# A change to a kernel

A Trainium2 kernel in raw Bass. Each change is traced through the code before it is run; then its result is given, and at the end why.

## The inputs

From the reference program:

~~~python
D_MODEL = 2048
BATCH = 1
SEQ = 256
DEPTH = 1
DEC_BATCH = 8
DEC_SEQ = 1
PAST_LEN = 2048
PAGE_SIZE = 128
D_MIX = D_MODEL
D_HGRN = D_MIX // 2
HGRN_DK = 128
HGRN_DV = 128
HGRN_HEADS = D_HGRN // HGRN_DV
D_FORGET = HGRN_HEADS * HGRN_DK
D_POOL = D_MIX - D_HGRN
POOL_WINDOWS = (2, 4, 8, 16)
N_POOL = len(POOL_WINDOWS)
D_PG = D_POOL // N_POOL
POOL_BUF = max(POOL_WINDOWS) - 1
D_IN = 2 * D_FORGET + 2 * D_HGRN + D_POOL
D_FF = -(-(8 * D_MODEL) // (3 * 256)) * 256
PLE_DIM = 256
CHUNK = 16
EPS = 1e-6
kernel_name = "hymba_hgrn2_multiscale_pool_decoder"
_drawn_inputs = setup_inputs
def setup_inputs(seed: int = 0) -> dict:
    key = jax.random.key(seed)
    ks = jax.random.split(key, 20)
    f32 = jnp.float32
    def nrm(k, shape, scale):
        return jax.random.normal(k, shape, f32) * scale
    def gain(k, shape):
        return 1.0 + 0.02 * jax.random.normal(k, shape, f32)
    return {
        'x_prompt': nrm(ks[0], (BATCH, SEQ, D_MODEL), 1.0),
        'x_sample': nrm(ks[1], (DEC_BATCH, DEC_SEQ, D_MODEL), 1.0),
        'state_hgrn': nrm(ks[2], (DEPTH, DEC_BATCH, HGRN_HEADS, HGRN_DK, HGRN_DV), 0.5),
        'state_pool': nrm(ks[3], (DEPTH, DEC_BATCH, POOL_BUF, D_POOL), 1.0),
        'p_prompt': nrm(ks[4], (DEPTH, BATCH, SEQ, PLE_DIM), 1.0),
        'p_sample': nrm(ks[5], (DEPTH, DEC_BATCH, DEC_SEQ, PLE_DIM), 1.0),
        'g_mix': gain(ks[6], (DEPTH, D_MODEL)),
        'w_in': nrm(ks[7], (DEPTH, D_MODEL, D_IN), D_MODEL ** -0.5),
        'lb_logits': nrm(ks[8], (DEPTH, D_FORGET), 0.5),
        'g_head': gain(ks[9], (DEPTH, HGRN_DV)),
        'w_pool': nrm(ks[10], (DEPTH, N_POOL, D_PG, D_PG), D_PG ** -0.5),
        'pool_scale': gain(ks[11], (DEPTH, D_POOL)),
        'w_out': nrm(ks[12], (DEPTH, D_MIX, D_MODEL), D_MIX ** -0.5),
        'g_ffn': gain(ks[13], (DEPTH, D_MODEL)),
        'w_gate_up': nrm(ks[14], (DEPTH, D_MODEL, 2 * D_FF), D_MODEL ** -0.5),
        'w_down': nrm(ks[15], (DEPTH, D_FF, D_MODEL), D_FF ** -0.5),
        'w_ple': nrm(ks[16], (DEPTH, PLE_DIM, D_MODEL), PLE_DIM ** -0.5),
        'g_ple': gain(ks[17], (DEPTH, D_MODEL)),
        'w_ple_gate': nrm(ks[18], (DEPTH, D_MODEL, D_MODEL), D_MODEL ** -0.5),
        'g_final': gain(ks[19], (D_MODEL,)),
    }
def setup_inputs(seed=0):
    import zlib
    import numpy as np
    out = dict(_drawn_inputs(seed))
    spreads = {}
    factors = {'g_head': 7.106, 'pool_scale': 5.444, 'g_ffn': 4.746, 'g_ple': 7.438, 'g_final': 2.91}
    for name, (base, spread) in spreads.items():
        noise = np.random.default_rng([zlib.crc32(name.encode()), seed]).standard_normal(out[name].shape)
        drawn = base * np.exp(spread * noise) if base else spread * noise
        out[name] = __import__('jax').numpy.asarray(drawn.astype(out[name].dtype))
    for name, factor in factors.items():
        out[name] = (out[name] * factor).astype(out[name].dtype)
    return out
~~~

## The kernel

This version passes the check below. Parts that the changes do not touch are left out, as marked.

~~~python
from contextlib import ExitStack
import numpy as np
import concourse.bass as bass
from concourse import mybir
ALU = mybir.AluOpType
ACT = mybir.ActivationFunctionType
F32 = mybir.dt.float32
F16 = mybir.dt.float16
U8 = mybir.dt.uint8
P = 128
D = 2048
KT = D // P
SEQ = 256
NSAMP = 8
TOK = SEQ + NSAMP
HEADS = 8
# ... lines 17 to 26 left out
COLS = 512
BLOCK_KT = 2
TPG = COLS // P
RAW_SLOTS = 4
HL_SLOTS = 8
AHEAD = 4
# ... lines 33 to 50 left out
    def __init__(self, prev, groups, bpg, closed=False, vstep=None, after_pad=0, dmas=1,
                 narrow=False, by_block=False, tpg=TPG):
        self.dmas, self.narrow = dmas, narrow
        self.groups, self.bpg, self.closed, self.after_pad = groups, bpg, closed, after_pad
# ... lines 55 to 97 left out
for _ in range(OUT_GROUPS - 1):
# ... lines 99 to 101 left out
for _ in range(OUT_GROUPS):
# ... lines 103 to 106 left out
S_DOWN = Stage(S_FFN, D // 256, FT // 4, vstep=FT // 4 + 1, by_block=True, tpg=2)
S_GATE = Stage(S_DOWN, 4, 8, after_pad=1, narrow=True)
# ... lines 109 to 112 left out
IN_KIND = ("q", "f", "v", "q", "f", "v", "g", "g", "u", "u")
IN_HALF = (0, 0, 0, 1, 1, 1, 0, 1, 0, 1)
IN_GATED = (0, 1, 3, 4, 6, 7)
IN_BLOCKS = S_IN.b_end
# ... lines 117 to 123 left out
X_TURN_AT, X_LOAD_AT, PT_AT, CONST_AT = 42, 16, 16, 8
# ... lines 125 to 146 left out
JOBS = [("xs", "dve"), ("xq", "dve"), ("vec", "dve")]
JOBS += [(f"n1_{k}", "dve") for k in range(KT)]
for _b in range(MIX_END):
    if _b == PT_AT:
        JOBS += [(f"pt_{k}", "dve") for k in range(2)]
    for _c in range(QUADS):
# ... lines 153 to 159 left out
        elif _r == 16:
            JOBS += [(f"cr_{_c}", "dve")]
        elif _r in (18, 19):
            JOBS += [(f"ks_{2 * _c + _r - 18}", "dve")]
        elif _r in (20, 21):
            JOBS += [(f"o_{2 * _c + _r - 20}", "act")]
        elif _r == 22:
            JOBS += [(f"sf_{_c}", "act")]
    for _p in range(PAIRS):
        _r = _b - SAMPLE_AT[_p]
        if _r == 0:
            JOBS += [(f"kv_{_p}", "act")]
        elif _r in (2, 4):
            JOBS += [(f"ou_{_p}_{_r - 2 + j}", "dve") for j in range(2)]
        elif _r == 10:
            JOBS += [(f"os_{_p}", "dve")]
    if _b == BUF_AT:
        JOBS += [("sb", "dve")]
    if _b in U_LAST_AT:
        JOBS += [(f"ut_{U_LAST_AT.index(_b)}", "act")]
    if _b == OSS_AT:
        JOBS += [("oss", "dve")]
    if _b in O_MIX_AT:
# ... lines 183 to 191 stand in the diff
LATE_COLS, LAST_COLS = slice(P, TOK), slice(0, P)
SUMS_BEHIND, LAST_TURNS_BEHIND, JOBS_BEHIND = 30, 8, 6
JOB = {name: n for n, (name, _) in enumerate(JOBS)}
JOB_BANKS = 4
MASKS = P + 2 * (P - 2)
def job_value(name):
    return JOB[name] + 1
def drained_value(n):
    return sum(e == JOBS[n][1] for _, e in JOBS[:n + 1])
def drain_of(name):
    return JOBS[JOB[name]][1], drained_value(JOB[name])
def build(nc, io):
    with ExitStack() as ctx:
        def sb(name, shape, dt=F32):
            return ctx.enter_context(nc.sbuf_tensor(name, shape, dt))
        def sem(name):
            return ctx.enter_context(nc.semaphore(name))
        raw = sb("raw", [P, RAW_SLOTS, BLOCK_KT * COLS])
        hl = sb("hl", [P, 2, HL_SLOTS * BLOCK_KT * COLS], F16)
# ... lines 211 to 214 left out
        big = sb("big", [P, 6 * HEADS * TOK])
        hid = sb("hid", [P, KT * TOK])
        n_hi = nrm[:, 0:KT * TOK // 2].bitcast(F16).rearrange("p (k t) -> p k t", t=TOK)
        n_lo = nrm[:, KT * TOK // 2:].bitcast(F16).rearrange("p (k t) -> p k t", t=TOK)
# ... lines 219 to 223 left out
        h_all = hid[:, :].rearrange("p (k t) -> p k t", t=TOK)
# ... lines 225 to 229 left out
        def part(n):
            return big[:, n * HEADS * TOK:(n + 1) * HEADS * TOK].rearrange("p (h t) -> p h t", t=TOK)
# ... lines 232 to 234 left out
        ff_hi = big[:, 0:FFW].bitcast(F16).rearrange("p (k t) -> p k t", t=TOK)
        ff_lo = big[:, FFW:2 * FFW].bitcast(F16).rearrange("p (k t) -> p k t", t=TOK)
        xn_tok = big[:, 0:2 * D].rearrange("p (a d) -> p a d", a=2)
        ple_tok = big[:, 3 * D:3 * D + 2 * PLE].rearrange("p (a d) -> p a d", a=2)
        ple_smp = big[0:NSAMP, 3 * D + 2 * PLE:3 * D + 3 * PLE]
        vec_rows = big[0:NVEC, 3 * D + 3 * PLE:3 * D + 3 * PLE + P]
        junk = big[:, 4 * D:5 * D]
        masks_f = big[:, 5 * D:5 * D + MASKS]
        spare = xe[:, KT * TOK:]
        comb = spare[:, 0:2 * TOK]
        comb2 = comb.rearrange("p (a t) -> p a t", a=2)
        u2 = spare[:, 2 * TOK:2 * TOK + HALF_T]
# ... lines 247 to 252 stand in the diff
        scores = mix[:, 0:1024].rearrange("p (a h t) -> p a h t", a=2, h=4)
        k_end16 = mix[:, 1536:2560].bitcast(F16).rearrange("p (n h a d) -> p n h a d", n=2, h=4, a=2)
        v16 = mix[:, 2560:3584].bitcast(F16).rearrange("p (n h a v) -> p n h a v", n=2, h=4, a=2)
        sc16 = xe[:, 4160:5696].bitcast(F16).rearrange("p (n a h t) -> p n a h t", n=2, a=3, h=4)
        kv_smp = xe[:, 0:512].bitcast(F16).rearrange("p (s h j d) -> p s h j d", s=2, h=2, j=2)
# ... lines 258 to 280 left out
        ident = sb("ident", [P, P])
# ... lines 282 to 328 left out
        landed = [sem(f"landed{s}") for s in range(RAW_SLOTS)]
        hi_done, lo_done, used = sem("hi_done"), sem("lo_done"), sem("used")
        acc_done, acc_free = sem("acc_done"), sem("acc_free")
        gate_ready = sem("gate_ready")
        job_done = sem("job_done")
        drained = {"act": sem("drained_act"), "dve": sem("drained_dve")}
        x_in = [sem("x_in0"), sem("x_in1"), sem("x_in_smp")]
        id_in, c_in, v_in, p_in, buf_in = sem("id_in"), sem("c_in"), sem("v_in"), sem("p_in"), sem("buf_in")
        state_in = [sem("state_in0"), sem("state_in1")]
        state_out = [sem("state_out0"), sem("state_out1")]
        stored, buf_stored = sem("stored"), sem("buf_stored")
        const_ready, idle_ready, xq_ready, ns_ready = sem("const_ready"), sem("idle_ready"), sem("xq_ready"), sem("ns_ready")
        xs_ready, ns_hi = sem("xs_ready"), sem("ns_hi")
        x_blk_in, masks_ready, x_ready = sem("x_blk_in"), sem("masks_ready"), sem("x_ready")
        sq_ready, mean_ready, rstd_ready, xn_ready = sem("sq_ready"), sem("mean_ready"), sem("rstd_ready"), sem("xn_ready")
        n_hi_ready, n_ready, n_odd = sem("n_hi_ready"), sem("n_ready"), sem("n_odd")
        q16_ready, s_hi_ready, s_lo_ready = sem("q16_ready"), sem("s_hi_ready"), sem("s_lo_ready")
        lev_ready, tot_ready, zero_ready = sem("lev_ready"), sem("tot_ready"), sem("zero_ready")
        tok_hi, sc_ready = sem("tok_hi"), sem("sc_ready")
        sf_out = sem("sf_out")
        pool_ready, pd_hi_ready, pd_ready = sem("pool_ready"), sem("pd_hi_ready"), sem("pd_ready")
        mix_tmp, mix_hi, mix_ready = sem("mix_tmp"), sem("mix_hi"), sem("mix_ready")
        chain = sem("chain")
        esum_ready, hsq_ready, diag_ready = sem("esum_ready"), sem("hsq_ready"), sem("diag_ready")
# ... lines 353 to 358 stand in the diff
        t_ready, sum_ready, p1_ready, up_chain, ff_hi_ready = (
            sem(n) for n in ("t_ready", "sum_ready", "p1_ready", "up_chain", "ff_hi_ready"))
        down_sums, down_p1, h_ready, nh_ready = (sem(n) for n in ("down_sums", "down_p1", "h_ready", "nh_ready"))
        half_done = sem("half_done")
        named = {"used": used, "acc_done": acc_done}
        def ntmp(k):
            return (a32, tg32)[k % 4 // 2][:, k % 2, :]
        def y_bank(eng, name):
            eng.wait_ge(job_done, job_value(name))
            return wrk[:, JOB[name] % JOB_BANKS, :]
        def y_cols(c):
            return slice(Y_GROUPS[c][0] * P, (Y_GROUPS[c][-1] + 1) * P)
        def late_bank(n, cols):
            return n if cols is LATE_COLS else n - LATE_TILES[0]
        def wait_tile(eng, st, i, n, j=0):
            name, value = st.tile_done(i, n, j)
            eng.wait_ge(named[name], value)
        def rows(ap):
            return ap.rearrange("o (k p) n -> p (o k) n", p=P)
# ... lines 378 to 383 stand in the diff
            def load(st, i, j, src, first=False):
                if not first:
                    sp.wait_ge(lo_done, st.block(i, j) - st.raw_before(i, j) + 1)
                s = st.raw_slot(j)
                dst = raw[:, s, :]
                if st.dmas == 2:
                    dst = dst.rearrange("p (k s n) -> p k s n", k=BLOCK_KT, s=2)
                    for half in range(2):
                        sp.dma_start(dst[:, :, half, :], src[:, :, half, :]).then_inc(landed[s], 16)
                    return
                if len(src.shape) == 3:
                    dst = dst.rearrange("p (k n) -> p k n", k=src.shape[1])
                elif len(src.shape) == 4:
                    dst = dst.rearrange("p (g k n) -> p g k n", g=src.shape[1], k=src.shape[2])
                sp.dma_start(dst, src).then_inc(landed[s], 16)
            def std(w):
                return lambda i, j: w[:, 2 * j:2 * j + 2, bass.ds(i * COLS, COLS)]
# ... lines 401 to 404 left out
            sp.dma_start(x_tok[:, 0, :], io["x_prompt"][0, 0:P, :]).then_inc(x_in[0], 16)
            sp.dma_start(x_tok[:, 1, :], io["x_prompt"][0, P:SEQ, :]).then_inc(x_in[1], 16)
# ... lines 407 to 415 left out
            for i, st in enumerate(S_OUT_P):
                for j in range(4):
                    load(st, 0, j, std(w_out)(i, 4 + j))
            for j in range(4):
                load(S_PLE, 0, j, w_ple[:, :, j * COLS:(j + 1) * COLS])
            for j in range(8):
                load(S_FFN0, 0, j, w_gu[:, 2 * j:2 * j + 2, :, 0:256])
            with sp.Fori(0, S_FFN.groups) as i:
                for j in range(8):
                    load(S_FFN, i, j, gate_up(i, j))
            with sp.Fori(0, S_DOWN.groups) as i:
                for j in range(S_DOWN.bpg):
                    load(S_DOWN, i, j, w_down[:, 4 * j:4 * j + 4, bass.ds(i * 256, 256)])
            for j in range(8):
                load(S_GATE, 0, j, std(w_gate)(0, j))
            with sp.Fori(1, S_GATE.groups - 1) as i:
                for j in range(8):
# ... lines 433 to 438 stand in the diff
            sp.wait_ge(drained["act"], drain_of("yp_3_1")[1])
            sp.dma_start(io["y_prompt"][0, P:SEQ, Y_EARLY:], y_tok[:, 1, Y_EARLY:]).then_inc(stored, 16)
            sp.wait_ge(drained["act"], drain_of("yq")[1])
            sp.dma_start(io["y_sample"].rearrange("b o (k d) -> (b o k) d", d=P), y_smp).then_inc(stored, 16)
            for n, cols in enumerate((slice(0, Y_CUT), slice(Y_CUT, Y_LATE))):
                sp.wait_ge(y_scaled, 3 + n)
                sp.dma_start(io["y_prompt"][0, 0:P, cols], y_tok[:, 0, cols]).then_inc(stored, 16)
            sp.wait_ge(stored, 16 * 6)
            sp.wait_ge(buf_stored, 16 * 3)
            sp.wait_ge(sf_out, 16 * QUADS)
            sp.wait_ge(state_out[0], 16 * PAIRS)
            sp.wait_ge(state_out[1], 16 * PAIRS)
        @block.gpsimd
        def _(pool):
# ... lines 453 to 455 left out
            for name, n in VEC_ROWS:
                at = VEC_AT[name][0]
                src = io[name].rearrange("a (k p) -> (a k) p", p=P) if name != "g_final" else \
                    io[name].rearrange("(k p) -> k p", p=P)
                pool.dma_start(vec_rows[at:at + n, :], src).then_inc(v_in, 16)
# ... lines 461 to 465 left out
            pool.wait_ge(drained["dve"], drain_of(f"n1_{KT - 1}")[1])
# ... lines 467 to 472 left out
            def x_blocks(ns):
                for n in ns:
                    m, q = n // 4, n % 4
                    pool.wait_ge(lo_done, X_LOAD_AT + AHEAD + 2 * n // 3)
                    src = io["x_prompt"][0, 32 * m:32 * m + 32, :].rearrange("r (k q f) -> r k q f", q=4, f=32)
                    pool.dma_start(x_blk[32 * q:32 * q + 32, :, 32 * m:32 * m + 32], src[:, :, q, :]).then_inc(x_blk_in, 16)
# ... lines 479 to 484 left out
            for p in range(PAIRS):
                for h in (2 * p, 2 * p + 1):
                    pool.wait_ge(drained["dve"], drain_of(f"ou_{p}_3")[1])
# ... lines 488 to 496 left out
                if p == 1:
                    pool.wait_ge(job_done, job_value("sb"))
# ... lines 499 to 501 left out
            pool.wait_ge(drained["act"], drain_of("ut_1")[1])
            pool.dma_start(io["new_pool_prompt"][0, 0, :, :], u_last[0:POOL_BUF, :]).then_inc(buf_stored, 16)
            pool.dma_start(io["new_pool_sample"][0, :, POOL_BUF - 1, :], u_last[POOL_BUF:, :]).then_inc(buf_stored, 16)
            for k in range(1, KT, 2):
# ... lines 506 to 511 stand in the diff
                act.wait_ge(landed[st.raw_slot(j)], 16 * st.landed(i, j))
                b = st.block(i, j)
                if not (isinstance(b, int) and b < HL_SLOTS):
                    act.wait_ge(used, b - st.hl_before(i, j) + 1)
                nc.scalar.activation(hi[:, st.hl_slot(j, half), :], raw[:, st.raw_slot(j), :], ACT.Copy,
# ... lines 517 to 529 left out
            def group(st, i, evac, nxt=None, between=None, done=AHEAD, late=0):
                for j in range(done, st.bpg):
                    split(st, i, j)
                    if between and j == AHEAD + 1:
                        between()
                if nxt is None:
                    for j in range(AHEAD - late):
                        split(st, i + 1, j)
                else:
                    for j in range(min(AHEAD, nxt.bpg)):
                        split(nxt, 0, j)
                evac()
                for j in range(AHEAD - late, AHEAD):
                    split(st, i + 1, j)
            def wait_job(name):
                act.wait_ge(job_done, job_value(name))
            act.dma_start(ident[:], io["c_ident"]).then_inc(id_in, 16)
# ... lines 547 to 559 left out
            def x_scaled(c):
                cols = slice(c * COLS, (c + 1) * COLS)
                nc.scalar.activation(xn_tok[:, 1, cols], x_tok[:, 1, cols], ACT.Copy, scale=rs10[:, 1:2]).then_inc(xn_act, 1)
            x_scaled(0)
            act.wait_ge(xs_ready, 1)
            nc.scalar.activation(n_hi[:, :, SEQ:TOK], xs_n, ACT.Copy).then_inc(ns_hi, 1)
# ... lines 566 to 579 left out
            def evict_in(i):
# ... lines 581 to 585 left out
                dst = v_all if IN_KIND[i] == "v" else u_all
                for n in range(TPG):
                    wait_tile(act, S_IN, i, n)
                    if IN_KIND[i] == "v":
# ... lines 590 to 592 left out
                        nc.scalar.activation(smp, acc[:, n, SEQ:TOK], ACT.Copy, scale=C_N).then_inc(acc_free, 1)
# ... lines 594 to 596 left out
            def pack_keys(c, l):
                if l == 0:
                    act.wait_ge(acc_free, TPG * (3 * c + 2))
                    if c:
                        wait_job(f"lv_{c - 1}_{LEVELS - 2}")
                        act.wait_ge(drained["act"], drain_of(f"o_{2 * c - 1}")[1])
                else:
                    act.wait_ge(lev_ready, 16 * c + 2 * l + 1)
                    wait_job(f"lv_{c}_{l - 1}")
                k = k_all[:, 4 * c:4 * c + 4, 0:SEQ].rearrange("p h (a n s k) -> p a h n s k", a=2, s=2, k=1 << l)
                to = k_pack.rearrange("p h (n s k) -> p h n s k", s=2, k=1 << l)
# ... lines 608 to 610 left out
            def quad_part(c, r):
                if r in range(0, 14, 2):
                    pack_keys(c, r // 2)
                if r in (9, 11):
                    name = f"vt_{2 * c + (r - 9) // 2}"
                    wait_job(name)
                    nc.scalar.activation(v16[:, 0, r - 9:r - 7], wrk[:, JOB[name] % JOB_BANKS, :]
                                         .rearrange("p (h a v) -> p h a v", h=2, a=2), ACT.Copy, scale=TSCALE).then_inc(tok_hi, 1)
                elif r == 16:
                    wait_job(f"cr_{c}")
                    nc.scalar.activation(sc16[:, 0, 2], wrk[:, JOB[f"cr_{c}"] % JOB_BANKS, :]
                                         .rearrange("p (h t) -> p h t", h=4), ACT.Copy, scale=TSCALE).then_inc(tok_hi, 1)
                elif r == 17:
                    act.wait_ge(drained["dve"], drain_of(f"lv_{c}_{LEVELS - 2}")[1])
                    nc.scalar.activation(sc16[:, 0, 0:2], scores, ACT.Copy, scale=TSCALE).then_inc(tok_hi, 1)
                elif r in (18, 19):
                    name = f"ks_{2 * c + r - 18}"
                    wait_job(name)
                    nc.scalar.activation(k_end16[:, 0, 2 * r - 36:2 * r - 34], wrk[:, JOB[name] % JOB_BANKS, :]
                                         .rearrange("p (h a v) -> p h a v", h=2, a=2), ACT.Copy, scale=TSCALE).then_inc(tok_hi, 1)
                elif r in (20, 21):
                    p = 2 * c + r - 20
                    wait_job(f"o_{p}")
                    if p:
                        act.wait_ge(drained["act"], drain_of(f"o_{p - 1}")[1])
# ... lines 636 to 640 left out
                    nc.scalar.activation(o_tok[:, 2 * p:2 * p + 2], o_ps, ACT.Copy, scale=C_T).then_inc(drained["act"], 1)
# ... lines 642 to 650 left out
            def sample_part(p, r):
                if r == 0:
# ... lines 653 to 655 left out
                    nc.scalar.activation(kv_smp, wrk[:, JOB[f"kv_{p}"] % JOB_BANKS, :].bitcast(F16)
                                         .rearrange("p (s h j d) -> p s h j d", s=2, h=2, j=2), ACT.Copy)\
                        .then_inc(drained["act"], 1)
                elif r in (5, 6):
                    h = 2 * p + r - 5
                    act.wait_ge(drained["dve"], drain_of(f"ou_{p}_3")[1])
                    if p:
                        wait_job(f"os_{p - 1}")
                    nc.scalar.activation(s_hi[h % 2], state[:, h % 2], ACT.Copy).then_inc(s_hi_ready, 1)
# ... lines 665 to 674 left out
            def square_h(i):
                for n in range(TPG):
                    act.wait_ge(acc_free, S_OUT_P[i].tile(0, n) + 1)
                    act.wait_ge(out_chain, i * TPG + (n + 1))
                    nc.scalar.activation(gate_t[:, n, :], h_all[:, i * TPG + n, :], ACT.Square).then_inc(hsq_ready, 1)
            for b in range(MIX_END):
# ... lines 681 to 693 left out
                if b in U_LAST_AT:
                    n = U_LAST_AT.index(b)
                    wait_job(f"ut_{n}")
                    nc.scalar.activation(u_last[:, n * 512:(n + 1) * 512],
                                         wrk[0:POOL_BUF + NSAMP, JOB[f"ut_{n}"] % JOB_BANKS, :], ACT.Copy)\
                        .then_inc(drained["act"], 1)
                if b == PD_HI_AT:
                    act.wait_ge(pool_ready, len(WINDOWS))
                    act.wait_ge(pd_ready, 1)
                    nc.scalar.activation(pd_hi, pd_all, ACT.Copy, scale=NSCALE).then_inc(pd_hi_ready, 1)
# ... lines 704 to 714 left out
            for j in range(4):
# ... lines 716 to 724 left out
                for k in ((), range(0, 2), range(2, 6), range(6, KT))[j]:
# ... lines 726 to 728 left out
                    nc.scalar.activation(n_hi[:, k, :], ntmp(k), ACT.Copy).then_inc(n_hi_ready, 1)
# ... lines 730 to 735 left out
            def ff_high(i):
                act.wait_ge(ffn_chain, i + 1)
                nc.scalar.activation(ff_hi[:, bass.ds(i * 2, 2), :], a32[:], ACT.Copy).then_inc(ff_hi_ready, 1)
            def ffn_group(i, nxt, i_nxt):
# ... lines 740 to 749 left out
                nc.scalar.activation(comb[:, 0:HALF_T], banks[1].p1, ACT.Copy).then_inc(p1_ready, 1)
# ... lines 751 to 753 left out
            def next_high(i):
                act.wait_ge(h_ready, i + 1)
                at = bass.ds(i * 2, 2)
                nc.scalar.activation(n_hi[:, at, :], h_all[:, at, :], ACT.Copy, scale=HSCALE).then_inc(nh_ready, 1)
            def down_group(i, half, nxt, first=False):
# ... lines 759 to 772 left out
                if not first:
                    act.wait_ge(used, S_DOWN.block(i, S_DOWN.bpg - 1) + (1 if nxt is S_DOWN else 0))
                    nc.scalar.activation(comb[:, 0:HALF_T], banks[half].p1, ACT.Copy).then_inc(down_p1, 1)
            down_group(0, 0, S_DOWN, first=True)
            down_group(1, 1, S_DOWN)
            with act.Fori(1, S_DOWN.groups // 2 - 1) as i:
                down_group(i * 2, 0, S_DOWN)
                down_group(i * 2 + 1, 1, S_DOWN)
            down_group(S_DOWN.groups - 2, 0, S_DOWN)
            down_group(S_DOWN.groups - 1, 1, S_GATE)
            act.wait_ge(e_ready, KT)
            group(S_GATE, 0, lambda: gates(S_GATE, 0, range(TPG), C_H), between=lambda: next_high(S_DOWN.groups - 1))
# ... lines 785 to 806 stand in the diff
            nc.scalar.activation(rs[:, 1:3], rs[:, 1:3], ACT.Sqrt).then_inc(rstd_ready, 1)
            late_sigmoid(2, LAST_COLS, 3)
            act.wait_ge(rs_final, 1)
            nc.scalar.activation(y_tok[:, 1, Y_LATE:], y_bank(act, "yp_3_1"), ACT.Copy, scale=rs[:, 1:2])\
                .then_inc(drained["act"], 1)
            nc.scalar.activation(y_smp, y_bank(act, "yq")[:, 0:P], ACT.Copy, scale=rs[:, 2:3]).then_inc(drained["act"], 1)
# ... lines 813 to 816 left out
            nc.scalar.activation(y_tok[:, 0, Y_LATE:], y_bank(act, "yp_3_0"), ACT.Copy, scale=rs[:, 0:1])\
                .then_inc(drained["act"], 1)
            act.wait_ge(drained["act"], drain_of("yp_3_0")[1])
            act.dma_start(io["y_prompt"][0, 0:P, Y_LATE:], y_tok[:, 0, Y_LATE:]).then_inc(stored, 16)
        @block.vector
        def _(dve):
            links = [0]
            stt, ts, tt = nc.vector.scalar_tensor_tensor, nc.vector.tensor_scalar, nc.vector.tensor_tensor
            def link(ins):
                if isinstance(ins, str):
                    dve.wait_ge(drained["dve"], drain_of(ins)[1])
# ... lines 828 to 835 left out
            def group(st, i, evac, nxt=None, between=None, done=AHEAD, late=0):
                later = [(st, i, j) for j in range(done, st.bpg)]
                later += [(st, i + 1, j) for j in range(AHEAD - late)] if nxt is None else \
                    [(nxt, 0, j) for j in range(min(AHEAD, nxt.bpg))]
                for n, s in enumerate(later):
                    split(*s)
                    if between:
                        between(n)
                evac()
                for j in range(AHEAD - late, AHEAD):
                    split(st, i + 1, j)
            def wait_job(name):
                dve.wait_ge(job_done, job_value(name))
# ... lines 849 to 852 left out
            def token_rstd(name, n):
                ts(ss[:, 0:2], bank(name)[:, 0:2], 1.0 / D, EPS, ALU.mult, ALU.add)
                link(drain(ts(ss[0:NSAMP, 2:3], bank(name)[0:NSAMP, 2:3], 1.0 / D, EPS, ALU.mult, ALU.add), name))
# ... lines 856 to 858 left out
            def rstd_row(name, n):
                link(drain(ts(h_sq, bank(name)[:, 0:TOK], 1.0 / D, EPS, ALU.mult, ALU.add), name))
# ... lines 861 to 863 left out
            def drain(ins, name):
                ins.then_inc(drained["dve"], 1)
                return name
# ... lines 867 to 880 left out
            link(drain(nc.vector.tensor_copy(x_s, bank("xs")[:, 0:KT * NSAMP].rearrange("p (k b) -> p k b", b=NSAMP)), "xs"))
# ... lines 882 to 885 left out
            drain(ts(ss10[:, 2:], bank("xq")[:, 0:NSAMP], 1.0 / D, EPS, ALU.mult, ALU.add), "xq")
# ... lines 887 to 889 left out
            dve.wait_ge(drained["dve"], drain_of("xq")[1])
            nc.vector.reciprocal(rs10, ss10).then_inc(mean_ready, 1)
            wait_job("vec")
            drain(nc.vector.tensor_copy(vec[:], bank("vec")[:, 0:NVEC]), "vec")
            dve.wait_ge(drained["dve"], drain_of("vec")[1])
# ... lines 895 to 915 left out
            tt(n_lo[:, :, SEQ:TOK], xs_n, n_hi[:, :, SEQ:TOK], ALU.subtract).then_inc(ns_ready, 1)
            for k in range(KT):
# ... lines 918 to 924 left out
                drain(stt(n_lo[:, k, 0:SEQ], bank(f"n1_{k}")[:, 0:SEQ], gm8[:, k:k + 1], n_hi[:, k, 0:SEQ],
# ... lines 926 to 1006 left out
            def sample_halves(c):
# ... lines 1008 to 1013 left out
                src = [x[:, hs, SEQ:TOK].unsqueeze(3).to_broadcast([P, 4, NSAMP, 2]) for x in (k_all, v_all)]
# ... lines 1015 to 1025 left out
            def take_scores(c, l):
                name = f"lv_{c}_{l}"
                dve.wait_ge(drained["dve"], drain_of(f"lv_{c}_{l - 1}" if l else f"dg_{c}_1")[1])
                src = bank(name).rearrange("p (h a k) -> p a h k", h=4, a=2)
# ... lines 1030 to 1088 left out
            def window(g):
# ... lines 1090 to 1093 left out
                dst = win[0]
# ... lines 1095 to 1097 left out
                while m < w:
                    last, dst = dst, win[n % 2]
# ... lines 1100 to 1148 left out
            for b in range(MIX_END):
# ... lines 1150 to 1224 left out
                if b in range(X_TURN_AT, X_TURN_AT + KT // 2):
                    ks = slice(2 * (b - X_TURN_AT), 2 * (b - X_TURN_AT) + 2)
# ... lines 1227 to 1292 left out
            def token_sums(t, x, f):
                r11, r21, r12, r22 = quarters(x)
                t1, t3, t2, t4 = (t[:, :, k] for k in range(4))
                dst, x, y, op = ((t1, r12, r11, ALU.subtract), (t3, r12, r22, ALU.add), (t2, t1, r22, ALU.add),
# ... lines 1297 to 1392 left out
            def next_low(i):
                dve.wait_ge(nh_ready, i + 1)
                at = bass.ds(i * 2, 2)
                stt(n_lo[:, at, :], h_all[:, at, :], HSCALE, n_hi[:, at, :], ALU.mult, ALU.subtract).then_inc(n_ready, 2)
# ... lines 1397 to 1489 left out
            def gate_tile(i, n, summed=True):
                dve.wait_ge(gate_ready, i * TPG + (SIG_GATE + n + 1))
                h = tile_of(h_all, i, n)
                stt(tg32[:, 0, :], gate_t[:, n, :], one(g_ple, i, n), tile_of(e_all, i, n),
                    ALU.mult, ALU.mult).then_inc(acc_free, 1)
                dve.wait_ge(acc_free, S_GATE.tile(i, n) + 1)
# ... lines 1496 to 1501 left out
            def evac_gate(i):
                for n in range(TPG):
                    gate_tile(i, n)
            at, n = VEC_AT["g_ple"]
            g_ple = vec[:, at:at + n]
            gf = VEC_AT["g_final"][0]
            g_fin = vec[:, gf:gf + KT]
            def gained(i, ns=range(TPG)):
                for n in ns:
# ... lines 1511 to 1524 stand in the diff
                stt(t, gate_t[:, n, cols], one(g_ple, last_gate, n), tile_of(e_all, last_gate, n)[:, cols],
                    ALU.mult, ALU.mult).then_inc(tail_chain, 1)
                dve.wait_ge(tail_chain, at + 1)
                tt(h, h, t, ALU.add).then_inc(tail_chain, 1)
# ... lines 1529 to 1533 left out
            def late_gain(n, toks):
                h = tile_of(h_all, last_gate, n)[:, toks]
                ts(h, h, one(g_fin, last_gate, n), None, ALU.mult).then_inc(hg_part, 1)
            def late_rstd(name, at, n, cols, value):
                v, r = ss[:, cols], rs[:, cols]
                wait_job(name)
                link(drain(ts(v, bank(name)[:, 0:n], 1.0 / D, EPS, ALU.mult, ALU.add), name))
                nc.vector.reciprocal(r, v).then_inc(mean_ready, 1)
                dve.wait_ge(rstd_ready, at)
                newton(r, v, rt[:, 0:n]).then_inc(rs_final, 1)
                dve.wait_ge(rs_final, value)
            def scaled(a, cols):
                ts(y_tok[:, a, cols], y_tok[:, a, cols], rs[:, a:a + 1], None, ALU.mult).then_inc(y_scaled, 1)
# ... lines 1547 to 1561 stand in the diff
            dve.wait_ge(tail_chain, 7)
            both = [x[:, SEQ:TOK].unsqueeze(2).to_broadcast([P, NSAMP, KT]) for x in (h_ssq, h_sq)]
            tt(smp_sums.rearrange("p (b k) -> p b k", k=KT), both[0], both[1], ALU.add).then_inc(tail_chain, 1)
            late_gain(2, slice(P, SEQ))
            dve.wait_ge(tail_chain, 6)
            late_gain(3, slice(P, SEQ))
# ... lines 1568 to 1574 stand in the diff
            late_gain(2, LAST_COLS)
# ... lines 1576 to 1582 stand in the diff
        def _(pe):
            mm = nc.tensor.matmul
            def first_block(small):
                for kk in range(BLOCK_KT):
                    pe.wait_ge(drained["dve"], drain_of(f"n1_{kk}")[1])
                    for n in range(TPG):
                        out, cols = acc[:, n, 0:TOK], slice(kk * COLS + n * P, kk * COLS + (n + 1) * P)
                        mm(out, hi[:, 0, cols], n_hi[:, kk, :], start=kk == 0, stop=False)
                        mm(out, hi[:, 0, cols], n_lo[:, kk, :], start=False, stop=False)
                        last = mm(out, lo[:, 0, cols], n_hi[:, kk, :], start=False, stop=False)
# ... lines 1593 to 1595 left out
                for _ in small:
                    pass
            def stream(st, i, x_hi, x_lo, ready=None, layout=None, sigmoid_frees=False, woven=None, blocks=None):
                for j in range(blocks or st.bpg):
                    pe.wait_ge(lo_done, st.block(i, j) + 1)
                    if ready:
                        ready(j)
                    small = woven(j) if woven else iter(())
                    narrow = st.one_tile(i)
                    if st is S_IN and j == 0 and i == 0:
                        first_block(small)
                        continue
                    for n in (j // 2,) if narrow else range(TPG):
                        if j == 0 or st.closed or (narrow and j % 2 == 0):
                            t = st.tile(i, n, j)
                            if st is S_IN and IN_KIND[i - 1] == "f":
                                pe.wait_ge(gate_ready, TPG * IN_GATED.index(i - 1) + n + 1)
                            elif sigmoid_frees:
                                pe.wait_ge(gate_ready, t - (S_GATE.t0 - SIG_GATE) - (TPG - 1))
                            elif not (isinstance(t, int) and t < TPG):
                                pe.wait_ge(acc_free, t - (TPG - 1))
                        out = acc[:, n, 0:TOK]
                        for kk in range(8 if narrow else BLOCK_KT):
                            at, kt = layout(j, n, kk) if layout else (kk * COLS + n * P, BLOCK_KT * j + kk)
                            if narrow:
                                at, kt = kk * P, 8 * (j % 2) + kk
                            wh = hi[:, st.hl_slot(j), at:at + P]
                            wl = lo[:, st.hl_slot(j), at:at + P]
                            first = kk == 0 and (j == 0 or st.closed)
                            final = kk == BLOCK_KT - 1 and (j == st.bpg - 1 or st.closed)
                            if narrow:
                                first, final = kk == 0 and j % 2 == 0, kk == 7 and j % 2 == 1
                            mm(out, wh, x_hi[:, kt, :], start=first, stop=False)
                            next(small, None)
                            mm(out, wh, x_lo[:, kt, :], start=False, stop=False)
                            next(small, None)
                            last = mm(out, wl, x_hi[:, kt, :], start=False, stop=final)
                            if narrow:
                                if kk == 7:
                                    last.then_inc(used, 1)
                            elif kk == BLOCK_KT - 1:
                                if n == TPG - 1:
                                    last.then_inc(used, 1)
                                elif final:
                                    last.then_inc(acc_done, 1)
                            next(small, None)
                    for _ in small:
                        pass
# ... lines 1644 to 1647 left out
            def job(name):
                n = JOB[name]
                if n >= JOB_BANKS:
                    pe.wait_ge(drained[JOBS[n - JOB_BANKS][1]], drained_value(n - JOB_BANKS))
                return wrk[:, n % JOB_BANKS, :]
# ... lines 1653 to 1663 left out
            last.then_inc(job_done, 1)
# ... lines 1665 to 1667 left out
            mm(job("xq")[:, 0:NSAMP], ones[:], xs_ssq, start=True, stop=True).then_inc(job_done, 1)
            idle_matmuls(IDLE_MMS[2])
            pe.wait_ge(v_in, 16 * len(VEC_ROWS))
            nc.tensor.transpose(job("vec")[:, 0:NVEC], vec_rows, ident[0:NVEC, 0:NVEC]).then_inc(job_done, 1)
# ... lines 1672 to 1676 left out
            def n_features(k):
# ... lines 1678 to 1683 left out
                nc.tensor.transpose(out[:, P:SEQ], xn_tok[:, 1, k * P:(k + 1) * P], ident[:]).then_inc(job_done, 1)
# ... lines 1685 to 1688 left out
            def first_ready(j):
                if j == 0:
                    pe.wait_ge(ns_ready, 1)
                else:
                    pe.wait_ge(drained["dve"], drain_of(f"n1_{2 * j + 1}")[1])
# ... lines 1694 to 1698 left out
            def ple_features():
# ... lines 1700 to 1705 left out
                for k, out in enumerate(outs):
                    nc.tensor.transpose(out[:, SEQ:TOK], ple_smp[:, k * P:(k + 1) * P], ident[0:NSAMP, 0:NSAMP])\
                        .then_inc(job_done, 1)
# ... lines 1709 to 1780 left out
            def pair_out(p):
# ... lines 1782 to 1784 left out
                for h in range(2):
                    hq = 2 * (p % 2) + h
                    for q, parts in enumerate(((0,), (2, 1))):
                        dst = out[:, (2 * h + q) * P:(2 * h + q + 1) * P]
# ... lines 1789 to 1888 left out
            def out_ready(j):
                if j == 0:
                    pe.wait_ge(drained["dve"], drain_of("ot_1")[1])
                    pe.wait_ge(mix_ready, 2)
                if j == 2:
                    pe.wait_ge(drained["dve"], drain_of(f"ot_{PAIRS - 1}")[1])
            for i, st in enumerate(S_OUT_O):
# ... lines 1896 to 1899 left out
                stream(st, 0, m_hi, m_lo, ready=out_ready if i == 0 else None,
                       woven=lambda j: behind(JOBS_BEHIND, in_jobs(IN_BLOCKS + 4 * i + j)))
# ... lines 1902 to 1904 left out
            def token_sums(name, summed, value):
# ... lines 1906 to 1910 left out
                last.then_inc(job_done, 1)
            def sum_h(j):
                if j == 1:
                    token_sums("hs", out_chain, TPG + KT)
                if j == 2:
# ... lines 1916 to 1918 left out
                    mm(out[:, SEQ:TOK], ones[0:NSAMP, :], diag_smp, start=True, stop=True).then_inc(job_done, 1)
# ... lines 1920 to 1975 left out
            mm(out[:, 0:TOK], ones[:], e_ssq, start=True, stop=True).then_inc(job_done, 1)
# ... lines 1977 to 2010 left out
                    down_block(i, half, j, plain, final)
            down_group(0, 0, plain=True)
            down_group(1, 1)
            with pe.Fori(1, S_DOWN.groups // 2 - 1) as i:
                down_group(i * 2, 0)
# ... lines 2016 to 2037 stand in the diff
                for j in (2 * n, 2 * n + 1):
                    pe.wait_ge(lo_done, S_GATE.block(last_gate, j) + 1)
                    for kk in range(8):
                        kt, slot = 8 * (j % 2) + kk, S_GATE.hl_slot(j)
                        wh, wl = hi[:, slot, kk * P:(kk + 1) * P], lo[:, slot, kk * P:(kk + 1) * P]
                        begin = j == 2 * n and kk == 0
                        end = j == 2 * n + 1 and kk == 7
                        mm(out, wh, n_hi[:, kt, cols], start=begin, stop=False)
                        next(small, None)
                        mm(out, wh, n_lo[:, kt, cols], start=False, stop=False)
                        next(small, None)
                        last = mm(out, wl, n_hi[:, kt, cols], start=False, stop=end)
                        if not end:
                            next(small, None)
                last.then_inc(tail_acc, 1)
                for _ in small:
                    pass
            def late_sums():
                out = job("ya")
                pe.wait_ge(tail_chain, 8)
                for src in (h_ssq, h_sq):
                    mm(out[:, 0:1], src[:, P:SEQ], ones[:, 0:1], start=src is h_ssq, stop=src is h_sq)
                mm(out[:, 1:2], smp_sums, ones[:, 0:1], start=True, stop=True).then_inc(job_done, 1)
                yield
                out = job("yp_3_1")
                for n, k in enumerate(range(12, 16)):
                    if k >= 14:
                        pe.wait_ge(hg_part, k - 13)
                    last = nc.tensor.transpose(out[:, n * P:(n + 1) * P], h_all[:, k, P:SEQ], ident[:])
                    if k == 15:
                        last.then_inc(job_done, 1)
                    yield
# ... lines 2070 to 2076 stand in the diff
            def last_turns(ks):
                for k in ks:
                    last = nc.tensor.transpose(turns[:, (k - 12) * P:(k - 11) * P], h_all[:, k, 0:P], ident[:])
                    if k == 15:
                        last.then_inc(job_done, 1)
                    yield
            pe.wait_ge(hg_ready, KT - 2)
            late_pass(3, LAST_COLS, behind(LAST_TURNS_BEHIND, last_turns((12, 13))))
# ... lines 2085 to 2087 left out
            for _ in last_turns((14,)):
                pass
            pe.wait_ge(tail_chain, 15)
            mm(sums[:, 0:1], h_sq[:, LAST_COLS], ones[:, 0:1], start=False, stop=True).then_inc(job_done, 1)
            pe.wait_ge(hg_part, 5)
            for _ in last_turns((15,)):
# ... lines 2094 to 2116 left out
def kernel(**inputs):
# ... lines 2118 to 2122 left out
    for name, a in given.items():
        arrays[f"in_{name}_dram"] = a
        io[name] = nc.dram_tensor(f"in_{name}_dram", a.shape, mybir.dt.from_np(a.dtype), kind="ExternalInput").ap()
    for name, shape in _OUTS:
        io[name] = nc.dram_tensor(f"out_{name}_dram", shape, F32, kind="ExternalOutput").ap()
# ... lines 2128 to 2130 left out
~~~

## The check

Each version is built for the chip and then run in the instruction-level simulator with its race detector on. The run must end, and the outputs must be finite and agree with the reference within bounds. A version can fail by a data race, a semaphore race, a deadlock, NaN or inf, wrong values, a read of memory that it has not written, or a refusal by the build. The simulator fills memory that was never written with NaN and refuses most reads of bytes that still belong to an earlier tile.

## Change 1, to the kernel above

~~~diff
--- before.py
+++ after.py
@@ -183,9 +183,6 @@
         JOBS += [(f"ot_{O_MIX_AT.index(_b)}", "dve")]
 JOBS += [("hs", "dve"), ("hb", "dve"), ("es", "dve")]
 Y_GROUPS = (range(0, 4), range(4, 8), range(8, 12))
-Y_AT = (1, 3, 5)
-for _c in range(3):
-    JOBS += [(f"yp_{_c}_0", "dve"), (f"yp_{_c}_1", "act")]
 JOBS += [("ya", "dve"), ("yp_3_1", "act"), ("yq", "act"), ("yb", "dve"), ("yp_3_0", "act")]
 Y_LATE, Y_CUT, Y_EARLY = 12 * P, 6 * P, 8 * P
 LATE_TILES = (2, 3)
@@ -247,6 +244,8 @@
         e_sq, e_ssq = (spare[:, 660 + n * TOK:660 + (n + 1) * TOK] for n in range(2))
         x_blk = big[:, 4 * HEADS * TOK:4 * HEADS * TOK + KT * SEQ].rearrange("p (k t) -> p k t", t=SEQ)
         y_tok = big[:, 0:2 * D].rearrange("p (a d) -> p a d", a=2)
+        y_blk = big[:, 5 * D // 2:5 * D // 2 + 12 * SEQ].rearrange("p (c m k f) -> p c m k f", c=3, m=8, f=32)
+        y_rows = nc.dram_tensor("y_rows", (3, 32, 8, COLS), F32, kind="Internal").ap()
         h_smp, y_smp = (big[:, 2 * D + n * P:2 * D + (n + 1) * P] for n in range(2))
         pd_hi = big[:, 0:HEADS * TOK // 2].bitcast(F16).rearrange("p (k t) -> p k t", t=TOK)
         pd_lo = big[:, HEADS * TOK // 2:HEADS * TOK].bitcast(F16).rearrange("p (k t) -> p k t", t=TOK)
@@ -353,6 +352,7 @@
         out_chain, ffn_chain, down_chain, gate_chain = (sem(n) for n in ("out_chain", "ffn_chain", "down_chain", "gate_chain"))
         e_rstd, e_ready, osq_ready, kv4_ready, xn_bc, rs_final = sem("e_rstd"), sem("e_ready"), sem("osq_ready"), sem("kv4_ready"), sem("xn_bc"), sem("rs_final")
         y_scaled = sem("y_scaled")
+        y_turned, y_out, y_in = sem("y_turned"), sem("y_out"), sem("y_in")
         tail_acc, tail_sig, tail_chain, hg_part = sem("tail_acc"), sem("tail_sig"), sem("tail_chain"), sem("hg_part")
         rs0_ready, xn_act, packed = sem("rs0_ready"), sem("xn_act"), sem("packed")
         ff_ready, hg_ready, xn_o = sem("ff_ready"), sem("hg_ready"), sem("xn_o")
@@ -378,6 +378,16 @@
         w_in, w_out, w_ple, w_down, w_gate = (rows(io[n]) for n in ("w_in", "w_out", "w_ple", "w_down", "w_ple_gate"))
         w_gu = io["w_gate_up"].rearrange("o (k p) (s n) -> p (o k) s n", p=P, s=2)
         w_pool = io["w_pool"].rearrange("o g (k p) n -> p (o g) k n", p=P)
+        def y_turns(queue, c):
+            queue.wait_ge(y_turned, 2 * (c + 1))
+            for q in range(4):
+                dst = y_rows[c].rearrange("r m (k q f) -> q r (m k) f", q=4, f=32)[q]
+                src = y_blk[32 * q:32 * q + 32, c].rearrange("r m k f -> r (m k) f")
+                queue.dma_start(dst, src).then_inc(y_out, 16)
+            queue.wait_ge(y_out, 16 * 4 * (c + 1))
+            for a in range(2):
+                for m in range(4):
+                    queue.dma_start(y_tok[32 * m:32 * m + 32, a, y_cols(c)], y_rows[c, :, 4 * a + m, :]).then_inc(y_in, 16)
         block = ctx.enter_context(nc.Block())
         @block.sync
         def _(sp):
@@ -433,6 +443,7 @@
                     load(S_GATE, i, j, std(w_gate)(i, j))
             for j in range(8):
                 load(S_GATE, S_GATE.groups - 1, j, one_tile(w_gate)(S_GATE.groups - 1, j))
+            y_turns(sp, len(Y_GROUPS) - 1)
             sp.wait_ge(y_scaled, 1)
             sp.dma_start(io["y_prompt"][0, P:SEQ, 0:Y_EARLY], y_tok[:, 1, 0:Y_EARLY]).then_inc(stored, 16)
             sp.wait_ge(y_scaled, 2)
@@ -506,6 +517,8 @@
                 pool.wait_ge(n_hi_ready, KT + k + 1)
                 pool.wait_ge(xn_ready, X_SCALED + k + 1)
                 nc.gpsimd.tensor_tensor(n_lo[:, k, :], ntmp(k), n_hi[:, k, :], ALU.subtract).then_inc(n_odd, 1)
+            for c in range(len(Y_GROUPS) - 1):
+                y_turns(pool, c)
         @block.scalar
         def _(act):
             def split(st, i, j, half=0):
@@ -785,22 +798,16 @@
             with act.Fori(1, S_GATE.groups - 1) as i:
                 group(S_GATE, i, lambda: gates(S_GATE, i, range(TPG), C_H, reuse=True))
             last = S_GATE.groups - 1
-            def y_taken(c):
-                nc.scalar.activation(y_tok[:, 1, y_cols(c)], y_bank(act, f"yp_{c}_1")[:, 0:len(Y_GROUPS[c]) * P], ACT.Copy)\
-                    .then_inc(drained["act"], 1)
             def late_sigmoid(n, cols, value):
                 act.wait_ge(tail_acc, value)
                 src = acc[:, late_bank(n, cols), cols]
                 nc.scalar.activation(gate_t[:, n, cols], src, ACT.Sigmoid, scale=C_H).then_inc(tail_sig, 1)
             split(S_GATE, last, 4)
             split(S_GATE, last, 5)
-            y_taken(0)
             gates(S_GATE, last, (0,), C_H, reuse=True)
             split(S_GATE, last, 6)
             split(S_GATE, last, 7)
-            y_taken(1)
             gates(S_GATE, last, (1,), C_H, reuse=True)
-            y_taken(2)
             late_sigmoid(2, LATE_COLS, 1)
             late_sigmoid(3, LATE_COLS, 2)
             act.wait_ge(mean_ready, 6)
@@ -1511,14 +1518,17 @@
                     dve.wait_ge(gate_chain, (i * TPG + n) * 3 + 2)
                     h = tile_of(h_all, i, n)[:, 0:SEQ]
                     ts(h, h, one(g_fin, i, n), None, ALU.mult).then_inc(hg_ready, 1)
+            def turned(c):
+                for n in range(2):
+                    dve.wait_ge(hg_ready, c * TPG + (2 * n + 2))
+                    of = h_all[:, c * TPG + 2 * n:c * TPG + 2 * n + 2, 0:SEQ].rearrange("p k (m f) -> p k m f", f=32)
+                    to = y_blk[:, c, :, 2 * n:2 * n + 2, :].rearrange("p m k f -> p k m f")
+                    nc.vector.transpose(to, of).then_inc(y_turned, 1)
             group(S_GATE, 0, lambda: (dve.wait_ge(e_ready, KT), evac_gate(0)),
                   between=lambda n: next_low(S_DOWN.groups - 1) if n == 1 else None)
-            with dve.Fori(1, S_GATE.groups - 1) as i:
-                group(S_GATE, i, lambda: evac_gate(i), between=lambda n: gained(i - 1) if n == 5 else None)
+            for i in range(1, S_GATE.groups - 1):
+                group(S_GATE, i, lambda: evac_gate(i), between=lambda n: (gained(i - 1), turned(i - 1)) if n == 5 else None)
             last_gate = S_GATE.groups - 1
-            def y_taken(c):
-                n = len(Y_GROUPS[c]) * P
-                drain(nc.vector.tensor_copy(y_tok[:, 0, y_cols(c)], y_bank(dve, f"yp_{c}_0")[:, 0:n]), f"yp_{c}_0")
             def late_tile(n, cols, sig, at, summed):
                 dve.wait_ge(tail_sig, sig)
                 h, t, sq = tile_of(h_all, last_gate, n)[:, cols], tg32[:, 0, cols], h_sq[:, cols]
@@ -1547,15 +1557,13 @@
             split(S_GATE, last_gate, 4)
             gained(last_gate - 1)
             split(S_GATE, last_gate, 5)
-            y_taken(0)
+            turned(last_gate - 1)
             gate_tile(last_gate, 0)
             split(S_GATE, last_gate, 6)
             split(S_GATE, last_gate, 7)
             gained(last_gate, (0,))
-            y_taken(1)
             gate_tile(last_gate, 1)
             gained(last_gate, (1,))
-            y_taken(2)
             dve.wait_ge(gate_chain, (last_gate * TPG + 2) * 3)
             late_tile(2, LATE_COLS, 1, 0, True)
             late_tile(3, LATE_COLS, 2, 4, False)
@@ -1568,7 +1576,7 @@
             tt(h_smp.rearrange("p (b k) -> p b k", k=KT), h_all[:, :, SEQ:TOK].rearrange("p k b -> p b k"),
                g_fin.unsqueeze(1).to_broadcast([P, NSAMP, KT]), ALU.mult).then_inc(hg_part, 1)
             late_rstd("ya", 7, 2, slice(1, 3), 1)
-            dve.wait_ge(drained["act"], drain_of("yp_2_1")[1])
+            dve.wait_ge(y_in, 16 * 8 * len(Y_GROUPS))
             scaled(1, slice(0, Y_EARLY))
             scaled(1, slice(Y_EARLY, Y_LATE))
             late_tile(2, LAST_COLS, 3, 8, True)
@@ -1576,7 +1584,6 @@
             late_tile(3, LAST_COLS, 4, 12, False)
             late_gain(3, LAST_COLS)
             late_rstd("yb", 8, 1, slice(0, 1), 2)
-            dve.wait_ge(drained["dve"], drain_of("yp_2_0")[1])
             scaled(0, slice(0, Y_CUT))
             scaled(0, slice(Y_CUT, Y_LATE))
         @block.tensor
@@ -2016,22 +2023,11 @@
                 down_group(i * 2 + 1, 1)
             down_group(S_DOWN.groups - 2, 0)
             down_group(S_DOWN.groups - 1, 1, final=True)
-            def y_transposes(c):
-                ks = Y_GROUPS[c]
-                pe.wait_ge(hg_ready, ks[-1] + 1)
-                for a in range(2):
-                    out = job(f"yp_{c}_{a}")
-                    for n, k in enumerate(ks):
-                        last = nc.tensor.transpose(out[:, n * P:(n + 1) * P], h_all[:, k, a * P:(a + 1) * P], ident[:])
-                        if k == ks[-1]:
-                            last.then_inc(job_done, 1)
-                        yield
             stream(S_GATE, 0, n_hi, n_lo, ready=lambda j: pe.wait_ge(n_ready, KT // 2 + 2 * j + 2))
             with pe.Fori(1, S_GATE.groups - 1) as i:
                 stream(S_GATE, i, n_hi, n_lo, sigmoid_frees=True)
             last_gate = S_GATE.groups - 1
-            stream(S_GATE, last_gate, n_hi, n_lo, sigmoid_frees=True, blocks=2 * LATE_TILES[0],
-                   woven=lambda j: y_transposes(Y_AT.index(j)) if j in Y_AT else iter(()))
+            stream(S_GATE, last_gate, n_hi, n_lo, sigmoid_frees=True, blocks=2 * LATE_TILES[0])
             def late_pass(n, cols, small):
                 out = acc[:, late_bank(n, cols), cols]
                 pe.wait_ge(gate_ready, SIG_GATE + last_gate * TPG + (n + 1 - TPG if cols is LATE_COLS else n - 1))
@@ -2070,7 +2066,7 @@
                 pe.wait_ge(hg_part, 3)
                 nc.tensor.transpose(job("yq")[:, 0:P], h_smp, ident[:]).then_inc(job_done, 1)
                 yield
-            late_pass(2, LATE_COLS, y_transposes(2))
+            late_pass(2, LATE_COLS, iter(()))
             late_pass(3, LATE_COLS, iter(()))
             late_pass(2, LAST_COLS, behind(SUMS_BEHIND, late_sums()))
             sums, turns = job("yb"), job("yp_3_0")
~~~

### Trace

1. The hunks, in the diff's order.
 - `JOBS`: six `yp_0..2_*` entries go, moving the indices and `wrk` banks of `ya`, `yp_3_1`, `yq`, `yb`, `yp_3_0`.
 - Views: `y_blk` (inside `big`) and the DRAM tensor `y_rows` are new.
 - Semaphores: `y_turned`, `y_out`, `y_in` are new.
 - `y_turns(queue, c)`: four DMAs from `y_blk` to `y_rows`, a wait on `y_out`, eight DMAs from `y_rows` to `y_tok`.
 - sync queue: `y_turns(sp, 2)` after the last weight load.
 - gpsimd queue: `y_turns(pool, c)` for c = 0, 1 at its end.
 - scalar: `y_taken` goes.
 - vector: `turned(c)` is added, the gate `Fori` becomes a Python loop, `y_taken` goes, and a `y_in` wait replaces the drain waits.
 - tensor: `y_transposes` goes from the last gate stream and `late_pass`.

2. Job numbering. The tail list is now `hs, hb, es, ya, yp_3_1, yq, yb, yp_3_0`. `job(name)` waits for the drain of the job four earlier: `yp_3_1` for `hs`, `yq` for `hb`, `yb` for `es`, `yp_3_0` for `ya`. Does `job("yp_3_0")` block before `ya` is produced? It comes after `late_pass(2, LAST_COLS, behind(SUMS_BEHIND, late_sums()))`, which emits `ya`. The vector engine drains `ya` in `late_rstd("ya", 7, ...)`, before it needs the last passes. The drained counts are computed from `JOBS`, and each removed drain goes with its entry. No cycle.

3. Space of `y_blk`. `big` has 6·8·264 = 12672 fp32 columns. `y_blk` is columns 5120 to 8192, with k = 3072/(3·8·32) = 4. `y_tok` is 0 to 4096, and `h_smp`, `y_smp` are 4096 to 4352, so these are disjoint. Earlier contents are `ff_hi` and `ff_lo`: with FT = 44, FFW = 5808, so both overlap `y_blk`. The first `turned(0)` runs in gate group 1 after `hg_ready` reaches 2, behind `evac_gate(0)`, which needs completed gate matmuls. TensorE writes in program order, so the down matmuls that read `ff_*` are over. The same chain covers the earlier DMA writes into `y_tok`. Some other names over these columns are defined in left-out lines.

4. Layout. `of` is [128, 2, 8, 32] and `to` is [128, 2, 8, 32] after reordering. The Trainium skill's VectorE page says the transpose works on 32×32 blocks, so `y_blk[32q+r, c, m, k, f]` holds `h_all[32q+f, 4c+k, 32m+r]`. The store sends it to row r, block m, column 128k+32q+f of `y_rows[c]`. In `(m k)` the strides are 512 and 128, with four k per m, so the merge is uniform. The load puts `y_rows[c, :, 4a+m, :]`, [32, 512], on partitions 32m to 32m+31 at `y_cols(c)`. Token 128a+32m+r gets feature 512c+128k+32q+f. Values are right, and all 512 columns of each row are written by the four q DMAs.

5. `y_turned`. Only the vector engine raises it, by 1, twice per group: 2, 4, 6. gpsimd waits for 2 and 4, sync for 6. `turned(c)` waits for `hg_ready` at 4c+2 and 4c+4. `gained(c)` raises it to 4c+4 just before on the same engine: c = 0 gives 2 and 4, c = 2 gives 10 and 12. `later` in `group` has 8 entries, so n == 5 exists. Sound.

6. The unrolled vector loop. Middle groups are i = 1, 2. `gained(0); turned(0)` run in group 1, `gained(1); turned(1)` in group 2, and the last group runs `gained(2); turned(2)`. The wait arithmetic is the same with integers. No count changes for the scalar and tensor loops.

7. `y_in`. Three groups × eight DMAs × 16 = 384, and the vector engine waits for `16 * 8 * len(Y_GROUPS)` = 384, the full sum. Two queues raising it is harmless because only the total is awaited. `scaled(1, ...)` and later `scaled(0, ...)` follow it on the same engine. Sound.

8. `y_out`. Each group adds 4·16 = 64, and `queue.wait_ge(y_out, 16 * 4 * (c + 1))` asks for 64 (c = 0, gpsimd), 128 (c = 1, gpsimd), 192 (c = 2, sync). On gpsimd alone, c = 1 is issued after the wait for 64, so those are ordered. The question is whether c = 2's increments, raised from sync, can arrive while gpsimd still waits for 64 or 128.

9. What holds sync back. Before `y_turns(sp, 2)` it issues weight loads, whose `load` waits on `lo_done`. Then it waits for `y_turned` ≥ 6, raised by the vector engine. For `turned(2)` that engine waits on `hg_ready`, its own chain; it waits on `y_in` only much later, after `late_rstd("ya", ...)`. No printed wait makes sync or the vector engine observe gpsimd's `y_out` or c = 0, 1 transfers before sync issues its four c = 2 stores. The c = 2 stores read `y_blk` behind the wait for `y_turned`.

10. A run by numbers. `y_out` stands at 64 after c = 0. gpsimd issues the four c = 1 stores; sync sees `y_turned` = 6 and issues its four. If c = 2 lands first, `y_out` becomes 128 with no c = 1 byte confirmed, and gpsimd's wait for 128 passes. It then reads `y_rows[1]`, perhaps still unwritten. The Trainium skill's DMA page warns of exactly this where two DMAs in flight share one semaphore, and says nothing orders DMAs across engines. If gpsimd is late, even the wait for 64 can be met by c = 2.

11. Does timing close it? Groups are a gate stream apart, so c = 1 will very likely land first, and values in an actual run would be right. But that is duration, not an ordering edge. Sync's wait for 192 is the whole sum and is safe; gpsimd's waits of 64 and 128 are the open ones.

12. Weighing. Layout, counts, job banks and `y_in` hold. The fault is that `y_out` is raised from two unordered queues while gpsimd awaits intermediate values. The detector should find that waits for 64 and 128 can be met by different increments. The DRAM read of `y_rows` behind such a wait is a data race as its consequence, ranked second. The forecast is a semaphore race on `y_out`.

Verdict before the run: it fails with a semaphore race (chance of passing: 12 in 100).

### Result

The version failed with a semaphore race.

~~~text
SemaphoreRace: SP (I-586) increments semaphore 174:y_out from 128 to 144 and is not ordered after Pool (I-774)'s wait for it >= 64, which can be met by Pool (I-769) (incremented it to 16), Pool (I-770) (incremented it to 32), Pool (I-771) (incremented it to 48), Pool (I-772) (incremented it to 64) and also by Pool (I-770) (incremented it to 32), Pool (I-771) (incremented it to 48), Pool (I-772) (incremented it to 64) and this update: on hardware the wait may pass after either.
~~~

## Trying a fix

Steps 8 to 10 found it. SP's increment of `y_out` from 128 to 144 is a c = 2 store; Pool's wait for 64 is c = 0's, counting I-769 to I-772. Each group needs its own semaphore, so no foreign increment can fill its count.

~~~diff
--- before.py
+++ after.py
@@ -353,5 +353,6 @@
         e_rstd, e_ready, osq_ready, kv4_ready, xn_bc, rs_final = sem("e_rstd"), sem("e_ready"), sem("osq_ready"), sem("kv4_ready"), sem("xn_bc"), sem("rs_final")
         y_scaled = sem("y_scaled")
-        y_turned, y_out, y_in = sem("y_turned"), sem("y_out"), sem("y_in")
+        y_turned, y_in = sem("y_turned"), sem("y_in")
+        y_out = [sem(f"y_out{c}") for c in range(len(Y_GROUPS))]
         tail_acc, tail_sig, tail_chain, hg_part = sem("tail_acc"), sem("tail_sig"), sem("tail_chain"), sem("hg_part")
         rs0_ready, xn_act, packed = sem("rs0_ready"), sem("xn_act"), sem("packed")
@@ -384,6 +385,6 @@
                 dst = y_rows[c].rearrange("r m (k q f) -> q r (m k) f", q=4, f=32)[q]
                 src = y_blk[32 * q:32 * q + 32, c].rearrange("r m k f -> r (m k) f")
-                queue.dma_start(dst, src).then_inc(y_out, 16)
-            queue.wait_ge(y_out, 16 * 4 * (c + 1))
+                queue.dma_start(dst, src).then_inc(y_out[c], 16)
+            queue.wait_ge(y_out[c], 16 * 4)
             for a in range(2):
                 for m in range(4):
~~~

Each `y_out[c]` receives exactly four increments of 16, and its only wait asks for all 64, so neither queue can satisfy the other's wait and every read of `y_rows[c]` follows its four stores. `y_in` is still awaited only at its total of 384. Two more semaphores are needed, with numbering near 174 and 256 on the core, of which some are reserved. The remaining risk is a race over `big` or the new DMA views that the first error hid; it looks small. Chance of passing: 85 in 100.

The patched version failed with a semaphore race.

~~~text
SemaphoreRace: SP (I-591) increments semaphore 174:y_in from 256 to 272 and is not ordered after Pool (I-12282)'s wait for it >= 256, which can be met by Pool (I-788) (incremented it to 144), Pool (I-789) (incremented it to 160), Pool (I-790) (incremented it to 176), Pool (I-791) (incremented it to 192), Pool (I-792) (incremented it to 208), Pool (I-793) (incremented it to 224), Pool (I-794) (incremented it to 240), Pool (I-795) (incremented it to 256) and also by Pool (I-789) (incremented it to 160), Pool (I-790) (incremented it to 176), Pool (I-791) (incremented it to 192), Pool (I-792) (incremented it to 208), Pool (I-793) (incremented it to 224), Pool (I-794) (incremented it to 240), Pool (I-795) (incremented it to 256) and this update: on hardware the wait may pass after either.
~~~

### A second try, on top of the first

The first fault is gone: `y_out` no longer appears, and `y_in`, the same slip one step further on, now shows. The first try wrongly took `y_in` as safe because the vector engine awaits its total. By the message, Pool's I-12282 waits for 256. No printed line asks for that, so it is likely a wait the build adds at Pool's end for its own DMAs. Pool raises `y_in` by 8·16 = 128 for c = 0 and again for c = 1, which makes 256; SP's I-591 belongs to c = 2 and takes it to 272. SP's loads follow only `y_out[2]`, so they are ordered neither after Pool's wait nor after Pool's loads and may fill its count. A repair must stop SP sharing that semaphore. One per group does so, and the vector engine then waits for 128 on each.

~~~diff
--- before.py
+++ after.py
@@ -353,5 +353,6 @@
         e_rstd, e_ready, osq_ready, kv4_ready, xn_bc, rs_final = sem("e_rstd"), sem("e_ready"), sem("osq_ready"), sem("kv4_ready"), sem("xn_bc"), sem("rs_final")
         y_scaled = sem("y_scaled")
-        y_turned, y_in = sem("y_turned"), sem("y_in")
+        y_turned = sem("y_turned")
+        y_in = [sem(f"y_in{c}") for c in range(len(Y_GROUPS))]
         y_out = [sem(f"y_out{c}") for c in range(len(Y_GROUPS))]
         tail_acc, tail_sig, tail_chain, hg_part = sem("tail_acc"), sem("tail_sig"), sem("tail_chain"), sem("hg_part")
@@ -389,5 +390,5 @@
             for a in range(2):
                 for m in range(4):
-                    queue.dma_start(y_tok[32 * m:32 * m + 32, a, y_cols(c)], y_rows[c, :, 4 * a + m, :]).then_inc(y_in, 16)
+                    queue.dma_start(y_tok[32 * m:32 * m + 32, a, y_cols(c)], y_rows[c, :, 4 * a + m, :]).then_inc(y_in[c], 16)
         block = ctx.enter_context(nc.Block())
         @block.sync
@@ -1578,5 +1579,6 @@
                g_fin.unsqueeze(1).to_broadcast([P, NSAMP, KT]), ALU.mult).then_inc(hg_part, 1)
             late_rstd("ya", 7, 2, slice(1, 3), 1)
-            dve.wait_ge(y_in, 16 * 8 * len(Y_GROUPS))
+            for arrived in y_in:
+                dve.wait_ge(arrived, 16 * 8)
             scaled(1, slice(0, Y_EARLY))
             scaled(1, slice(Y_EARLY, Y_LATE))
~~~

Each `y_in[c]` is now raised by one queue, eight times 16, and every wait for its full 128 counts all eight loads. A wait for Pool's own DMAs can no longer meet an SP increment. The vector engine still sees all three groups before `scaled(1, ...)`. Two further semaphores are added, again near 174 of the 256 on the core, of which some are reserved. What remains is a value or data fault that the stop at this race hid; the layout and bank counts were recounted without one. Chance of passing: 85 in 100.

The patched version passed the check.

The passing run confirms the two splits together; the patched version was not run on a chip. The patch cures the fault, adds no wait beyond each group's full count, and keeps the change. "Each group needs its own semaphore" is too strong: by the code, one for each queue would do. `y_in` "still awaited only at its total of 384" was refuted by Pool's wait for 256, whose origin is a guess. "SP's loads follow only `y_out[2]`" omits `y_turned` and `lo_done`.

## Why change 1 failed

The rule is the message's: different sets of increments must not be able to meet one wait. An increment that the wait did not count is safe when it is ordered after the wait or after the increments that the wait counted. Sync's c = 2 increments of `y_out` had neither order: of the new path, sync waits only for `y_turned`, which the vector engine raises, and the vector engine reaches its wait for `y_in` later.

The second run puts `y_in` under the same rule. The vector engine's wait for 384 is the whole sum, but the check also found a wait on gpsimd for that queue's share. Judging only the waits in the printed lines was not enough.

Before the change these tiles went through `job_done` and `drained`, and no DMA semaphore was shared by gpsimd and sync on this path.

For `y_out` a chip could be harmed: the Trainium skill's DMA page says that two DMAs in flight on one semaphore can meet a wait before the first has landed, so gpsimd could read stale `y_rows`. For `y_in` no early read of `y_tok` is shown, since the vector engine awaited the total; by the printed lines the second split protects only gpsimd's own wait.

The trace in hindsight. The forecast was right. Steps 8 to 10 decided it and hold. Step 10's doubt, "even the wait for 64 can be met by c = 2", is the wait in the message; the pair for the wait of 128 was not reported.

Step 7 is right that 3·8·16 = 384 and that the vector engine waits for all of it. Its "Two queues raising it is harmless because only the total is awaited" is refuted by the first try's run, where gpsimd waits for less than the total. Step 12 repeats that `y_in` holds.

Step 3 left other names over the `y_blk` columns to unprinted lines; the patched version keeps `y_blk` there and passed. Step 12's data race on `y_rows` was never reported, and the separate semaphores for `y_out` close the way to it as well.

To carry over. When one helper issues DMAs from two queues on a shared semaphore, check each wait for less than the full sum, one that no printed line shows included, for whether the other queue's increments are ordered after it or after the increments that it counts; a semaphore for each group or queue removes the question.
